# A change to a kernel

A Trainium2 kernel in raw Bass. Each change is traced through the code before it is run; then its result is given, and at the end why.

## The inputs

From the reference program:

~~~python
D_MODEL = 1024
BATCH = 1
SEQ = 512
DEPTH = 1
CHUNK = 64
N_META = 16
Q_BLOCK = 128
EPS = 1e-6
ROPE_THETA = 10000.0
CONV_W = 256
CONV_K = 3
MLA_HEADS = 8
QK_NOPE = 64
QK_ROPE = 32
QK_HEAD = QK_NOPE + QK_ROPE
V_HEAD = 64
MLA_W = MLA_HEADS * V_HEAD
Q_RANK = 256
KV_RANK = 128
RET_HEADS = 4
RET_HEAD = 64
RET_W = RET_HEADS * RET_HEAD
D_MIX = CONV_W + MLA_W + RET_W
IN_SPLITS = (CONV_W, CONV_W, CONV_W, CONV_W, Q_RANK, KV_RANK, QK_ROPE, MLA_W, RET_W, RET_W, RET_W, RET_W)
D_IN = int(np.sum(IN_SPLITS))
IN_OFFSETS = tuple(int(o) for o in np.cumsum(IN_SPLITS)[:-1])
MIX_WIDTH = D_MODEL
ATTN_WIDTH = MIX_WIDTH // 2
CONV_WIDTH = MIX_WIDTH - ATTN_WIDTH
HEAD_DIM = 64
N_HEADS = ATTN_WIDTH // HEAD_DIM
DILATED_PATTERNS = ((128, 1), (512, 4), (2048, 16))
CONV_KERNEL = 31
N_EXPERTS = 16
CAPACITY_FACTOR = 2
D_FF_EXPERT = 2816
NEG_INF = -1e30
IN_COLS = 3 * ATTN_WIDTH + 2 * CONV_WIDTH
_drawn_inputs = setup_inputs
def setup_inputs(seed=0):
    out = dict(first_inputs(seed))
    for name, value in second_inputs(seed + 1).items():
        if name != "x":
            out[name + "_2"] = value
    return out
def setup_inputs(seed=0):
    import zlib
    import numpy as np
    out = dict(_drawn_inputs(seed))
    spreads = {}
    factors = {'conv_b': 5.803,
     'q_a_norm': 8.0,
     'kv_a_norm': 6.714,
     'q_norm': 8.0,
     'k_norm': 8.0,
     'ret_norm': 3.117,
     'norm1_g_2': 4.703,
     'q_norm_g_2': 8.0,
     'k_norm_g_2': 8.0,
     'conv_dw_b_2': 5.858,
     'conv_ln_g_2': 13.539,
     'conv_ln_b_2': 8.0,
     'norm2_g_2': 4.129}
    for name, (base, spread) in spreads.items():
        noise = np.random.default_rng([zlib.crc32(name.encode()), seed]).standard_normal(out[name].shape)
        drawn = base * np.exp(spread * noise) if base else spread * noise
        out[name] = __import__('jax').numpy.asarray(drawn.astype(out[name].dtype))
    for name, factor in factors.items():
        out[name] = (out[name] * factor).astype(out[name].dtype)
    return out
~~~

## The kernel

This version passes the check below. Parts that the changes do not touch are left out, as marked.

~~~python
from contextlib import ExitStack
import numpy as np
import concourse.bass as bass
from concourse import mybir
F32 = mybir.dt.float32
U32 = mybir.dt.uint32
ALU = mybir.AluOpType
ACT = mybir.ActivationFunctionType
AX = mybir.AxisListType
P = 128
D = 1024
KD = D // P
S = 512
NT = S // P
META = 16
LT = S + META
# ... lines 17 to 39 left out
RH2 = FJ * D
# ... lines 41 to 44 left out
XOFF = WS + 2 * WSLOT
PRE_AT = XOFF + NT * D
SMALL = PRE_AT + FF
TURNS = [2, 3, 1, 0]
PRM = {}
# ... lines 50 to 76 left out
        self.arena, self.at, self.end = arena, at, end
# ... lines 78 to 91 left out
def build(nc, x, meta, wd, w_uq, w_ukv, w_router, w1, w3, w2, prm, ident_d, tab_d, iota_d, mask_d, out):
    with ExitStack() as ctx:
        A = ctx.enter_context(nc.sbuf_tensor("arena", [P, TOTAL], F32))
        PS = ctx.enter_context(nc.psum_tensor("PS", [P, 8, 512], F32))
        PF = PS[:, :, :].rearrange("p b c -> p (b c)")
        def sem(name):
            return ctx.enter_context(nc.semaphore(name))
        X = A[:, XOFF:XOFF + NT * D].rearrange("p (t d) -> p t d", t=NT)
        sm = Carve(A, SMALL, TOTAL)
        ident = sm(P)
        prm_s = sm(NPRM)
        wr = sm(KD * E).rearrange("p (k e) -> p k e", k=KD)
        iota = sm(S + NT)
        iota_row, iota_tok = iota[:, 0:S], iota[:, S:S + NT]
        ones = sm(1)
        eps = sm(1)
        stat = sm(9)
        rstd = sm(9)
        newt = sm(16)
        var = sm(16)
        ms = [sm(16), sm(16)]
        rs = [sm(16), sm(16)]
        nmax = sm(4)
        lsum = sm(32)
        krs = sm(5)
        linv = sm(32)
        TB = sm.at
        tab = sm(NTAB)
        def prm_c(name, i=0, n=1):
            a, _ = PRM[name]
            return prm_s[:, a + i:a + i + n]
        def tab_c(name):
            a, n = TAB[name]
            return tab[:, a:a + n]
        mcc, mss, rcc, rss = (tab_c(n).rearrange("p (t c) -> p t c", t=5) for n in ("mcc", "mss", "rcc", "rss"))
        bcc, bss = (tab_c(n).rearrange("p (t c) -> p t c", t=4) for n in ("bcc", "bss"))
        dec = tab_c("dec").rearrange("p (h c) -> p h c", h=RH)
        cm = tab_c("cm")
        ret_ones = tab_c("rones")
        c1 = Carve(A, 0, WS)
        UT = c1(KD * LT).rearrange("p (k c) -> p k c", k=KD)
# ... lines 133 to 139 stand in the diff
        CKVT = c1(LT)
        MZ = c1(NT * 512)
        RQT = c1(2 * S).rearrange("p (j c) -> p j c", j=2)
        RKT = c1(2 * LT).rearrange("p (j c) -> p j c", j=2)
        RV = c1(5 * 256)
        UP0 = c1.at
        SRZ = c1(1024)
        XM = SRZ
        CU1 = c1(2 * (S + 2)).rearrange("p (b c) -> p b c", b=2)
        CG = c1(1028)[:, 0:1024].rearrange("p (b c) -> p b c", b=2)
        UPW = A[:, UP0:UP0 + 2 * 768 + 1024]
        CGF = CG.rearrange("p b c -> p (b c)")
        KR, KRQ, KRT = (CGF[:, 512 + 160 * i:672 + 160 * i].rearrange("p (t c) -> p t c", t=5) for i in range(3))
        QK0 = c1.at
        QTOK = [c1(768), c1(768)]
        KTOK = [c1(768), c1(768)]
        V1 = c1(5 * 512)
        QT = c1(MH * S).rearrange("p (h c) -> p h c", h=MH)
        KT = c1(MH * LT).rearrange("p (h c) -> p h c", h=MH)
        rq_a, rq_b = (c1(4 * 32).rearrange("p (t c) -> p t c", t=4) for _ in range(2))
        rk_a, rk_b = (c1(5 * 32).rearrange("p (t c) -> p t c", t=5) for _ in range(2))
        RT1, RT2 = c1(512), c1(512)
        SCR = c1(1024)
        SD = [A[:, QK0:QK0 + 1792], BUFA[:, 0:1792], A[:, c1.at - 2048:c1.at - 256], A[:, BUFA_AT + 1792:BUFA_AT + 3584]]
        SCZ = A[:, QK0 + 1792:QK0 + 2816]
        RSQ = [BUFA[:, 0:512], BUFA[:, 512:1024]]
        RVAR = [BUFA[:, 1024:1536], BUFA[:, 1536:2048]]
        RFAC = [A[:, QK0:QK0 + 512], A[:, QK0 + 512:QK0 + 1024]]
        RTMP = A[:, QK0 + 1024:QK0 + 1536]
        PB = [BUFA[:, LT * i:LT * (i + 1)] for i in range(4)] + [A[:, QK0 + LT * i:QK0 + LT * (i + 1)] for i in range(2)]
        PT = [a.rearrange("p (f c) -> p f c", f=2) for a in (A[:, QK0 + 2 * LT:QK0 + 2 * LT + 1024], SCR)]
        PM0 = QK0 + 2 * LT + 1024
        PM = [A[:, PM0 + P * i:PM0 + P * (i + 1)] for i in range(2)]
        PTM = A[:, PM0 + 256:PM0 + 384]
        VM = A[:, PM0 + 384:PM0 + 896]
        KRG = c1(160).rearrange("p (t c) -> p t c", t=5)
# ... lines 176 to 178 left out
        U2 = [U2f[:, 0:D], U2f[:, D:2 * D]]
# ... lines 180 to 186 left out
        QT2, KT2 = (c2(4 * S).rearrange("p (j c) -> p j c", j=4) for _ in range(2))
        SM = [A[:, 512 * i:512 * (i + 1)] for i in range(6)]
        PT2 = c2(1024).rearrange("p (f c) -> p f c", f=2)
        tq_a, tq_b, tk_a, tk_b = (c2(4 * 64).rearrange("p (t c) -> p t c", t=4) for _ in range(4))
# ... lines 191 to 194 left out
        RG += [c2(RW) for _ in range(2)]
# ... lines 196 to 200 left out
        H2N = A[:, WS + WSLOT:WS + WSLOT + NT * D].rearrange("p (t d) -> p t d", t=NT)
# ... lines 202 to 210 left out
        JUNK = A[:, cb_g:cb_g + D]
        YE = cb(512)
        XT = cb(512)
        H2TF = cb(D)
# ... lines 215 to 217 left out
        CNT = cb(4 * NT).rearrange("p (t c) -> p t c", t=NT)
        RANK = cb(NT)
        AFF, AEX = (cb(NT * E).rearrange("p (t e) -> p t e", t=NT) for _ in range(2))
        AUXE = cb(2 * NT).rearrange("p (t c) -> p t c", t=NT)
        IDG = cb(2)
        NMX, ESUM, EINV = cb(NT), cb(NT), cb(NT)
        WSL = [A[:, WS + i * WSLOT:WS + (i + 1) * WSLOT] for i in range(2)]
        names = """cst_in tab_in gp_ready ustat u_ready ut_psum ut_ready lat_psum sq_ready lat_ready stat_psum lat_exp
# ... lines 226 to 235 left out
        x_in = [sem(f"x_in{i}") for i in range(5)]
        ws_in = [sem(f"ws_in{i}") for i in range(2)]
# ... lines 238 to 241 left out
            return n - sum(n > m for m in PRE) if first else n - len(PRE)
        ws_level, level = [], [0, 0]
        for g, (_, parts) in enumerate(GROUPS):
            level[g % 2] += 16 * len(parts)
            ws_level.append(level[g % 2])
        released = {0: ("lat_psum", 4), 1: ("mz_psum", 4), 2: ("e_psum", 5), 3: ("e_psum", 12), 4: ("f_psum", 4),
                    5: ("f_psum", 8), 6: ("op_psum", 7), 7: ("op_psum", 8), 8: ("f2_psum", 4), 9: ("f2_psum", 8),
                    10: ("z_psum", 4), 11: ("z_psum", 8), 12: ("z_psum", 12)}
        def group(g):
            n = sum(c for _, c in GROUPS[g][1])
            return WSL[g % 2][:, 0:KD * n].rearrange("p (k c) -> p k c", k=KD)
        def score_banks(i):
            t = TURNS[i // MH]
            return [2 * (i % 2), 2 * (i % 2) + 1] if t == NT - 1 else [i % 2] if t == 0 else [i % 4]
        def score_free(i):
            return max([j + 1 for j in range(i) if set(score_banks(j)) & set(score_banks(i))], default=0)
        def out_bank(q):
            return q - 2 if q in (2, 3) else 2 + q % 2
        def toks(t):
            return (t * P, P) if t < NT else (S, META)
        def ucol(t):
            return META + t * P if t < NT else 0
        UTX, UTM = UT[:, :, META:LT], UT[:, :, 0:META]
        block = ctx.enter_context(nc.Block())
        @block.sync
        def _(sp):
            def load_group(g):
                if g >= 2:
                    name, v = released[g - 2]
                    sp.wait_ge(s[name], v)
                at = 0
                for c, n in GROUPS[g][1]:
                    sp.dma_start(group(g)[:, :, at:at + n],
                                 wd[GROUPS[g][0]].rearrange("(k p) c -> p k c", p=P)[:, :, c:c + n]).then_inc(ws_in[g % 2], 16)
                    at += n
            sp.dma_start(X[:, 0, :], x[0:P, :]).then_inc(x_in[0], 16)
# ... lines 278 to 289 stand in the diff
            sp.dma_start(iota, iota_d).then_inc(s["tab_in"], 16)
            sp.dma_start(QT[QH:QH + NT], mask_d[:, 0:S].unsqueeze(1).to_broadcast([NT, MH, S])).then_inc(s["tab_in"], 16)
            sp.dma_start(KT[QH:QH + NT], mask_d[:, S:S + LT].unsqueeze(1).to_broadcast([NT, MH, LT])).then_inc(s["tab_in"], 16)
            def spread(b):
                sp.wait_ge(s["gp_ready"], 3)
                sp.wait_ge(s["cu_done"], b + 1)
                for i in range(4):
                    for d in range(SH):
                        sp.dma_start(RG[4 * b + i][CG_W * d:CG_W * (d + 1), :],
                                     CU2[CG_W * i:CG_W * (i + 1), b, d:d + RW]).then_inc(rg_in[b], 16)
            for g in range(2, 11):
                load_group(g)
            spread(0), spread(1)
            load_group(11)
            spread(2), spread(3)
            for g in range(12, len(GROUPS)):
                load_group(g)
            sp.wait_ge(s["yt2_evac"], 4)
            sp.wait_ge(s["y2_done"], 4)
            w1v = w1.rearrange("e (k p) f -> e k p f", p=P)
            w3v = w3.rearrange("e (k p) f -> e k p f", p=P)
            w2v = w2.rearrange("e (h p j) d -> e h p (j d)", h=2, p=P)
            def chunk(e, n):
                if n < KD:
                    return w1v[e, n]
                if n < 2 * KD:
                    return w3v[e, n - KD]
                h, q = (n - 2 * KD) // 4, (n - 2 * KD) % 4
                return w2v[e, h][:, q * FF:(q + 1) * FF]
            def expert_loads(e, first):
                for n in range(CHUNKS):
                    i = place(n, first)
                    if first and n == PRE[0]:
                        continue
                    if first and i == SLOTS - 2:
                        sp.wait_ge(s["op2_psum"], 8)
                        sp.dma_start(PRE_IN[0], chunk(0, PRE[0])).then_inc(pre_in[0], 16)
                    if first and n == PRE[1]:
                        sp.dma_start(PRE_IN[1], chunk(0, n)).then_inc(pre_in[1], 16)
                        continue
                    if first and i >= SLOTS:
                        sp.wait_ge(s["ring_used"], n - SLOTS - (1 if n - SLOTS - len(PRE) < PRE[0] else 0))
                    if not first:
                        sp.wait_ge(s["ring_used"], e * CHUNKS + n - SLOTS + 1)
                    sp.dma_start(RING[i % SLOTS], chunk(e, n)).then_inc(ring_in[i % SLOTS], 16)
            expert_loads(0, True)
            with sp.Fori(1, E) as e:
                expert_loads(e, False)
            for n in range(2 * NT):
                sp.wait_ge(s["sc_add"], (E - 1) * 2 * NT + n + 1)
                t, d = n // 2, n % 2
                sp.dma_start(out[t * P:(t + 1) * P, d * 512:(d + 1) * 512], X[:, t, d * 512:(d + 1) * 512]).then_inc(s["out_done"], 16)
            sp.wait_ge(s["out_done"], 16 * 2 * NT)
        @block.gpsimd
        def _(gp):
# ... lines 345 to 347 left out
            gp.memset(stat, 1.0)
            gp.memset(rstd, 1.0)
# ... lines 350 to 354 left out
            gp.wait_ge(s["cst_in"], 32)
# ... lines 356 to 362 left out
            gp.tensor_scalar(REP[0:META, :].rearrange("p (h m) -> p h m", h=MH), ident[0:META, 0:META].unsqueeze(1).to_broadcast([META, MH, META]),
# ... lines 364 to 369 left out
            gp.tensor_tensor(tk_a, bcc, gain("k2", 64, 4), ALU.mult)
            gp.tensor_tensor(tk_b, bss, gain("k2s", 64, 4), ALU.mult)
            own.settle()
            own(gp.tensor_scalar(tq_a, tq_a, HD ** -0.5, None, ALU.mult))
            own(gp.tensor_scalar(tq_b, tq_b, HD ** -0.5, None, ALU.mult))
            own.settle()
            gp.memset(LN_ONES, 1.0 / S)
            gp.memset(CU2[:, :, 0:PAD], 0.0)
            gp.memset(CU2[:, :, PAD + S:CW], 0.0).then_inc(s["gp_ready"], 1)
            for b in range(4):
                if b == 2:
                    gp.wait_ge(s["ut_psum"], 5 + NT)
                w = prm_c("dw", b * NQ * SH, NQ * SH).unsqueeze(2).to_broadcast([P, NQ * SH, CG_W])
                pat = prm_c("pat", 0, CG_W).unsqueeze(1).to_broadcast([P, NQ * SH, CG_W])
                gp.tensor_tensor(DWD[b].rearrange("p (n c) -> p n c", c=CG_W), w, pat, ALU.mult).then_inc(s["dwd_ready"], 1)
            def add_blocks(src, ready):
                for j in range(1, 4):
                    gp.wait_ge(s[ready], j + 1)
                    i = gp.tensor_tensor(LA, src[:, 0, :] if j == 1 else LA, src[:, j, :], ALU.add)
                    if j < 3:
                        own(i)
                        own.settle()
                i.then_inc(s["ln_sum"], 1)
            add_blocks(CA, "cv_done")
            gp.wait_ge(s["mean_psum"], 1)
            add_blocks(LSQ, "lsq_done")
        @block.scalar
        def _(act):
            own = Own(act, s["act_own"])
            def rsqrt_seed(y, sums, inv_n):
                own(act.activation(y, sums, ACT.Ln, bias=eps[0:y.shape[0], :], scale=inv_n))
                own.settle()
                return act.activation(y, y, ACT.Exp, scale=-0.5)
            act.preload_act_table_set("natural_log_exp_and_others")
            act.wait_ge(s["gp_ready"], 1)
            for t in range(5):
# ... lines 406 to 414 stand in the diff
                act.wait_ge(s["lat_psum"], b + 1)
                src = PS[:, 4 + b, :] if b < 3 else PS[:, 7, 0:META]
                act.activation(SQ[:, b * 512:b * 512 + src.shape[1]], src, ACT.Square).then_inc(s["sq_ready"], 1)
            act.wait_ge(s["ut_ready"], 5)
            act.wait_ge(s["stat_psum"], 1)
            own(act.activation(rstd[:, 0:4], PS[:, 7, 32:36], ACT.Ln, bias=eps, scale=1.0 / 256))
            own(act.activation(rstd[:, 4:8], PS[:, 7, 36:40], ACT.Ln, bias=eps, scale=1.0 / 128))
            own(act.activation(rstd[0:META, 8:9], PS[0:META, 7, 40:41], ACT.Ln, bias=eps[0:META, :], scale=1.0 / 128))
            own.settle()
            act.activation(rstd, rstd, ACT.Exp, scale=-0.5).then_inc(s["lat_exp"], 1)
            for t in range(NT):
                act.wait_ge(s["mz_psum"], t + 1)
                if t >= 2:
                    act.wait_ge(s["mz_free"], t - 1)
                act.activation(SCR[:, (t % 2) * 512:(t % 2) * 512 + 512], PS[:, t % 2, :], ACT.Exp, scale=-1.0).then_inc(s["mz_exp"], 1)
            act.wait_ge(s["lat_rstd"], 1)
            def evac(t):
                _, n = toks(t)
                act.wait_ge(s["qk_psum"], t + 1)
                if t >= 2:
                    act.wait_ge(s["kT_psum"], t - 1)
                if t >= 1:
                    act.wait_ge(s["ms_ready"], t)
                if t < NT:
                    q = PS[:, 3:5, 0:384]
                    act.activation(QTOK[t % 2].rearrange("p (b c) -> p b c", b=2), q, ACT.Copy, scale=rstd[:, t:t + 1])
                    act.activation(QSQ[:, 0:768].rearrange("p (b c) -> p b c", b=2), q, ACT.Square, scale=rstd[:, t:t + 1])
                kv = PF[0:n, 5 * 512:7 * 512].rearrange("p (h c) -> p h c", h=MH)
                r = rstd[0:n, 4 + t:5 + t]
                act.activation(KTOK[t % 2][0:n, :].rearrange("p (h c) -> p h c", h=MH)[:, :, 0:NOPE], kv[:, :, 0:NOPE], ACT.Copy, scale=r)
                act.activation(QSQ[0:n, 768:1280].rearrange("p (h c) -> p h c", h=MH), kv[:, :, 0:NOPE], ACT.Square, scale=r)
                act.activation(V1[0:n, t * 512:(t + 1) * 512].rearrange("p (h c) -> p h c", h=MH), kv[:, :, NOPE:128], ACT.Copy,
                               scale=r).then_inc(s["qk_evac"], 1)
            def head_stats(t):
                _, n = toks(t)
                act.wait_ge(s["ms_ready"], t + 1)
# ... lines 451 to 470 left out
            for t in range(5):
                _, n = toks(t)
# ... lines 473 to 495 left out
            def ret_square(j):
                act.wait_ge(s["ro_psum"], j + 1)
                act.activation(RSQ[j], PS[:, 6 + j, :], ACT.Square).then_inc(s["ro_sq"], 1)
# ... lines 499 to 502 left out
            def probs(i):
                t = TURNS[i // MH]
                b = score_banks(i)[0]
                n = (t + 1) * P + META
# ... lines 507 to 509 left out
                act.activation(PB[i % 6][:, 0:n], PF[:, b * 512:b * 512 + n], ACT.Exp, bias=nmax[:, i % 4:i % 4 + 1],
                               accum_out=lsum[:, i:i + 1]).then_inc(s["p_done"], 1)
# ... lines 512 to 523 left out
            for k, t in enumerate(TURNS):
                act.wait_ge(s["xo_done"], 2 * k + 2)
                if k >= 2:
                    act.wait_ge(s["ut_psum"], 5 + k - 1)
                own(act.activation(U2[k % 2], X[:, t, :], ACT.Square, accum_out=stat[:, t:t + 1]))
                own.settle()
                rsqrt_seed(rstd[:, t:t + 1], stat[:, t:t + 1], 1.0 / D).then_inc(s["ustat"], 1)
# ... lines 531 to 544 left out
            for i in range(2 * NT):
# ... lines 546 to 548 left out
                act.activation(XSQ, PS[:, 4 + i % 4, :], ACT.Square).then_inc(s["z_sq"], 1)
# ... lines 550 to 555 left out
                if i == 4:
                    for j in range(4):
                        act.wait_ge(s["cen_done"], j + 1)
                        act.activation(LSQ[:, j, :], CA[:, j, :], ACT.Square).then_inc(s["lsq_done"], 1)
# ... lines 560 to 582 left out
            def probs2(i):
                act.wait_ge(s["nm2_ready"], i + 1)
                act.activation(SM[i % 6], SM[i % 6], ACT.Exp, scale=-1.0, bias=nmax[:, i % 4:i % 4 + 1],
                               accum_out=lsum[:, i:i + 1]).then_inc(s["p2_done"], 1)
# ... lines 587 to 605 left out
            def h2n_out(t):
                act.activation(H2N[:, t, :], X[:, t, :], ACT.Copy, scale=rstd[:, t:t + 1]).then_inc(s["h2n_ready"], 1)
            for t in range(NT):
# ... lines 609 to 612 left out
                own(act.activation(JUNK, X[:, t, :], ACT.Square, accum_out=stat[:, t:t + 1]))
                own.settle()
                rsqrt_seed(rstd[:, t:t + 1], stat[:, t:t + 1], 1.0 / D).then_inc(s["ustat"], 1)
                act.wait_ge(s["lg_sub"], t + 1)
                act.activation(AEX[:, t, :], PS[:, 7, t * E:(t + 1) * E], ACT.Exp, scale=rstd[:, t:t + 1], bias=NMX[:, t:t + 1],
                               accum_out=ESUM[:, t:t + 1]).then_inc(s["lg_exp"], 1)
# ... lines 619 to 627 left out
                act.activation(S1, PF[:, 0:FH], ACT.Silu).then_inc(s["s1_done"], 1)
                if not last_one:
                    gather_copy(e + 1)
                act.wait_ge(s["ht_psum"], e + 1)
                act.activation(HT[:, 0:4, :], PF[:, 0:4 * P].rearrange("p (j c) -> p j c", j=4), ACT.Copy).then_inc(s["ht_evA"], 1)
            gather_copy(0)
            expert(0, True, False)
            with act.Fori(1, E - 1) as e:
                expert(e, False, False)
            expert(E - 1, False, True)
        @block.vector
        def _(dve):
            own = Own(dve, s["dve_own"])
            def refine(y, sums, inv_n, have_v=None, signal=None):
                n, w = y.shape
                v, a = var[0:n, 0:w], newt[0:n, 0:w]
                if have_v is None:
                    own(dve.tensor_scalar(v, sums, inv_n, EPS, ALU.mult, ALU.add))
                own(dve.tensor_tensor(a, y, y, ALU.mult))
                own.settle()
                own(dve.scalar_tensor_tensor(a, a, -0.5, v, ALU.mult, ALU.mult))
                own.settle()
                i = dve.scalar_tensor_tensor(y, a, 1.5, y, ALU.add, ALU.mult)
                if signal:
                    i.then_inc(s[signal], 1)
                else:
                    own(i)
                    own.settle()
            def bc(ap, n):
                return ap.unsqueeze(2).to_broadcast([ap.shape[0], ap.shape[1], n])
            def rows(ap, h):
                return ap.unsqueeze(1).to_broadcast([ap.shape[0], h, ap.shape[1]])
            dve.wait_ge(s["gp_ready"], 1)
            dve.wait_ge(s["cst_in"], 32)
            for t in range(6):
                if t < 5:
# ... lines 664 to 671 stand in the diff
                    for f in range(2):
                        i = dve.tensor_tensor(UT[:, 4 * f:4 * f + 4, ucol(t - 1):ucol(t - 1) + n],
                                              PS[:, 2 * ((t - 1) % 2) + f, :].rearrange("p (k c) -> p k c", k=4)[:, :, 0:n],
                                              bc(prm_c("lnw", 4 * f, 4), n), ALU.mult)
                    i.then_inc(s["ut_ready"], 1)
            for b in range(4):
                dve.wait_ge(s["sq_ready"], b + 1)
                if b < 2:
                    i = dve.tensor_scalar(CQT[:, b * S:(b + 1) * S], PS[:, 4 + b, :], prm_c("qan", b), None, ALU.mult)
                elif b == 2:
                    i = dve.tensor_scalar(CKVT[:, 0:S], PS[:, 6, :], prm_c("kvan"), None, ALU.mult)
                else:
                    i = dve.tensor_scalar(CKVT[:, S:LT], PS[:, 7, 0:META], prm_c("kvan"), None, ALU.mult)
                i.then_inc(s["lat_ready"], 1)
            dve.wait_ge(s["kr_psum"], 1)
            dve.wait_ge(s["gp_ready"], 2)
            own(dve.tensor_copy(KR[:, 0:4, :], PS[:, 2, 0:128].rearrange("p (t c) -> p t c", t=4)))
            dve.tensor_copy(KR[0:META, 4, :], PS[0:META, 2, 128:160]).then_inc(s["kr_copied"], 1)
            dve.wait_ge(s["kr_copied"], 1)
            own(dve.tensor_tensor(KRQ, KR, KR, ALU.mult))
            own.settle()
            own(dve.tensor_reduce(krs, KRQ, AX.X, ALU.add))
            own.settle()
            own(dve.tensor_tensor(KRQ[:, :, 0:16], KR[:, :, 16:32], rk_b[:, :, 0:16], ALU.mult))
            own(dve.tensor_tensor(KRQ[:, :, 16:32], KR[:, :, 0:16], rk_b[:, :, 16:32], ALU.mult))
            own(dve.tensor_tensor(KRT, KR, rk_a, ALU.mult))
            own.settle()
            own(dve.tensor_tensor(KRG, KRQ, KRT, ALU.add))
            dve.wait_ge(s["lat_exp"], 1)
            own(dve.tensor_scalar(var[:, 0:4], PS[:, 7, 32:36], 1.0 / 256, EPS, ALU.mult, ALU.add))
            own(dve.tensor_scalar(var[:, 4:8], PS[:, 7, 36:40], 1.0 / 128, EPS, ALU.mult, ALU.add))
            own(dve.tensor_scalar(var[0:META, 8:9], PS[0:META, 7, 40:41], 1.0 / 128, EPS, ALU.mult, ALU.add))
            refine(rstd, None, None, have_v=True, signal="lat_rstd")
            def silu(e, z, dst):
                own(dve.tensor_scalar(e, e, 1.0, None, ALU.add))
                own.settle()
# ... lines 708 to 713 left out
            def reduce_heads(t):
                _, n = toks(t)
# ... lines 716 to 719 left out
                own(dve.tensor_reduce(m[0:n, 8:16], QSQ[0:n, 768:1280].rearrange("p (h c) -> p h c", h=MH), AX.X, ALU.add))
                if t < NT:
                    own(dve.tensor_reduce(m[:, 0:8], QSQ[:, 0:768].rearrange("p (h c) -> p h c", h=MH), AX.X, ALU.add))
                own.settle()
                dve.tensor_scalar(m[0:n, 8:16], m[0:n, 8:16], krs[0:n, t:t + 1], None, ALU.add).then_inc(s["ms_ready"], 1)
            def apply_heads(t):
                _, n = toks(t)
# ... lines 727 to 747 left out
            def kT_out(t):
                _, n = toks(t)
                kc = META + t * P if t < NT else 0
# ... lines 751 to 755 left out
            def rotate(t):
                _, n = toks(t)
# ... lines 758 to 765 left out
                src = PS[0:n, b, o:512].rearrange("p (h c) -> p h c", h=h)
                t1 = RT1[0:n, o:512].rearrange("p (h c) -> p h c", h=h)
                t2 = RT2[0:n, o:512].rearrange("p (h c) -> p h c", h=h)
                own(dve.tensor_tensor(t1, src, rows(rcc[0:n, t, :], h), ALU.mult))
                own(dve.tensor_tensor(t2[:, :, 0:32], src[:, :, 32:64], rows(rss[0:n, t, 0:32], h), ALU.mult))
                dve.tensor_tensor(t2[:, :, 32:64], src[:, :, 0:32], rows(rss[0:n, t, 32:64], h), ALU.mult).then_inc(s["e_free"], 1)
# ... lines 772 to 787 left out
            def ret_decay(i):
# ... lines 789 to 794 left out
                else:
                    ins = dve.tensor_tensor(SD[h][0:META, 1280:1792], PS[0:META, i % 2, :], dec[0:META, h, META:LT], ALU.mult)
# ... lines 797 to 858 left out
            def row_max(i):
                t, b = TURNS[i // MH], score_banks(i)[0]
                n = (t + 1) * P + META
# ... lines 862 to 864 left out
                dve.tensor_reduce(nmax[:, i % 4:i % 4 + 1], PF[:, b * 512:b * 512 + n], AX.X, ALU.max, negate=True).then_inc(s["nm_ready"], 1)
            def norm_p(n):
                c = (TURNS[n // 4] + 1) * P + META
# ... lines 868 to 871 left out
                for f in range(2):
                    h = (2 * n + f) % MH
                    p = PB[(2 * n + f) % 6]
                    dve.tensor_scalar(PM[n // 4 % 2][:, h * META:(h + 1) * META], p[:, 0:META], li[:, f:f + 1], None, ALU.mult)
                    i = dve.tensor_scalar(p[:, META:c], p[:, META:c], li[:, f:f + 1], None, ALU.mult)
# ... lines 877 to 905 left out
            def residual(q):
                t, n = TURNS[q // 2], q % 2
                dve.wait_ge(s["op_psum"], q + 1)
                xs = X[:, t, n * 512:(n + 1) * 512]
                dve.tensor_tensor(xs, xs, PS[:, out_bank(q), :], ALU.add).then_inc(s["xo_done"], 1)
            def norm_row(k):
                t = TURNS[k]
                dve.wait_ge(s["ustat"], 5 + k + 1)
                refine(rstd[:, t:t + 1], stat[:, t:t + 1], 1.0 / D)
                dve.tensor_scalar(U2[k % 2], X[:, t, :], rstd[:, t:t + 1], None, ALU.mult).then_inc(s["u_ready"], 1)
            def rowT_out(k):
                c = TURNS[k] * P
                dve.wait_ge(s["ut_psum"], 5 + k + 1)
# ... lines 919 to 922 left out
                i.then_inc(s["ut_ready"], 1)
# ... lines 924 to 951 left out
            for i in range(2 * NT):
# ... lines 953 to 957 left out
                dve.tensor_reduce(ms[i % 2][:, 0:8], XSQ.rearrange("p (h c) -> p h c", h=H2), AX.X, ALU.add).then_inc(s["z_ms"], 1)
# ... lines 959 to 994 left out
            def row_max2(i):
# ... lines 996 to 1001 left out
                dve.tensor_tensor_reduce(out=SM[i % 6], in0=PS[:, 2 * (i // 2 % 2) + i % 2, :], in1=cm[:, S - P - t * P:2 * S - P - t * P], scale=-1.0,
                                         scalar=3.0e38, op0=ALU.add, op1=ALU.min, accum_out=nmax[:, i % 4:i % 4 + 1]).then_inc(s["nm2_ready"], 1)
# ... lines 1004 to 1017 left out
            def residual2(i):
                t, n = i // 2, i % 2
                dve.wait_ge(s["op2_psum"], i + 1)
                xs = X[:, t, n * 512:(n + 1) * 512]
# ... lines 1022 to 1028 left out
            def row_rstd(t):
                dve.wait_ge(s["ustat"], 9 + t + 1)
                refine(rstd[:, t:t + 1], stat[:, t:t + 1], 1.0 / D)
            def logit_max(t):
                dve.wait_ge(s["lg_psum"], t + 1)
                own(dve.tensor_reduce(NMX[:, t:t + 1], PS[:, 7, t * E:(t + 1) * E], AX.X, ALU.max, negate=True))
                own.settle()
                dve.tensor_tensor(NMX[:, t:t + 1], NMX[:, t:t + 1], rstd[:, t:t + 1], ALU.mult).then_inc(s["lg_sub"], 1)
# ... lines 1037 to 1042 left out
            def count(t, c, bank, c0, c1, op, value, into):
                return dve.tensor_scalar(into[:, 0:c1 - c0], PS[:, bank, c0:c1], value[:, t, :], None, op, ALU.add, accum_out=CNT[:, t, c:c + 1])
            def count_equal(t, bank, value, into):
                return dve.scalar_tensor_tensor(into[:, 0:P], PS[:, bank, t * P:(t + 1) * P], value[:, t, :], TRI, ALU.is_equal, ALU.mult,
                                                accum_out=CNT[:, t, 2:3])
# ... lines 1048 to 1053 left out
            def count_last_tile(e, bank, value):
# ... lines 1055 to 1061 left out
                dve.tensor_reduce(RANK, CNT, AX.X, ALU.add).then_inc(s["rank_done"], 1)
# ... lines 1063 to 1096 left out
            def rank(e):
# ... lines 1098 to 1101 left out
                for t in range(NT - 1):
                    count_early(t, 7, AUXE[:, :, 1:2], [H2TF[:, 0:S], H2TF[:, S:D], G][t])
# ... lines 1104 to 1108 left out
                                  ALU.mult).then_inc(s["xe_ready"], 1)
            def slots_out(e):
                dve.wait_ge(s["idg_psum"], e + 1)
                dve.tensor_copy(IDG, PS[:, 7, 0:2]).then_inc(s["idg_ready"], 1)
            def expert(e, last_one):
                if not last_one:
                    rank(e + 1)
                dve.wait_ge(s["s1_done"], e + 1)
                dve.wait_ge(s["ring_used"], e * CHUNKS + 2 * KD)
                dve.tensor_tensor(HH, S1, PF[:, 3 * 512:3 * 512 + FH], ALU.mult).then_inc(s["hh_done"], 1)
                dve.wait_ge(s["idg_ready"], e + 1)
                dve.tensor_scalar(G, iota_row, IDG[:, 0:1], IDG[:, 1:2], ALU.is_equal, ALU.mult).then_inc(s["gates_ready"], 1)
                dve.wait_ge(s["ht_psum"], e + 1)
                dve.tensor_copy(HT[:, 4:FJ, :], PF[:, 4 * P:FH].rearrange("p (j c) -> p j c", c=P)).then_inc(s["ht_evD"], 1)
                if not last_one:
                    gather_out(e + 1)
                dve.wait_ge(s["ring_used"], (e + 1) * CHUNKS)
                dve.tensor_copy(YE, PS[:, 6, :]).then_inc(s["ye_ready"], 1)
                if not last_one:
                    dve.wait_ge(s["gates_ready"], e + 1)
                    slots_out(e + 1)
                for n in range(2 * NT):
                    t, d = n // 2, n % 2
                    dve.wait_ge(s["sc_psum"], e * (2 * NT) + n + 1)
                    xs = X[:, t, d * 512:(d + 1) * 512]
                    dve.tensor_tensor(xs, xs, PS[:, [3, 4, 5, 7][n % 4], :], ALU.add).then_inc(s["sc_add"], 1)
            gather_out(0)
            slots_out(0)
            with dve.Fori(0, E - 1) as e:
                expert(e, False)
            expert(E - 1, True)
        @block.tensor
        def _(pe):
            def project(dst, lhs, rhs, inc=None, v=None):
                for k in range(KD):
                    i = pe.matmul(dst, lhs(k), rhs(k), start=k == 0, stop=k == KD - 1)
# ... lines 1145 to 1164 stand in the diff
            for t in range(5):
                c, n = toks(t)
                i = project(PS[0:n, 2, 32 * t:32 * t + 32], lambda k: UT[:, k, ucol(t):ucol(t) + n], lambda k: w1g[:, k, 0:32])
            i.then_inc(s["kr_psum"], 1)
            pe.wait_ge(s["sq_ready"], 4)
            pe.wait_ge(s["lat_ready"], 4)
            pe.wait_ge(s["gp_ready"], 1)
            for t in range(NT):
                for b in range(2):
                    pe.matmul(PS[:, 7, 32 + t:33 + t], SQ[:, b * 512 + t * P:b * 512 + (t + 1) * P], ones, start=b == 0, stop=b == 1)
            for t in range(5):
                c, n = toks(t)
                i = pe.matmul(PS[0:n, 7, 36 + t:37 + t], SQ[:, 1024 + c:1024 + c + n], ones, start=True, stop=True)
            i.then_inc(s["stat_psum"], 1)
            for t in range(NT):
                if t >= 2:
                    pe.wait_ge(s["mz_free"], t - 1)
                project(PS[:, t % 2, :], lambda k: w1g[:, k, 32 + t * P:32 + (t + 1) * P], lambda k: UTX[:, k, :], "mz_psum")
            pe.wait_ge(s["tab_in"], 112)
            def up(t):
                c, n = toks(t)
                if t >= 1:
                    pe.wait_ge(s["qk_evac"], t)
                if t < NT:
                    for f in range(2):
                        for b in range(2):
                            pe.matmul(PS[:, 3 + f, 0:384], CQT[:, b * S + c:b * S + c + P], UPW[:, b * 768 + f * 384:b * 768 + (f + 1) * 384],
                                      start=b == 0, stop=b == 1)
                for f in range(2):
                    i = pe.matmul(PS[0:n, 5 + f, :], CKVT[:, c:c + n], UPW[:, 1536 + f * 512:1536 + (f + 1) * 512], start=True, stop=True)
                i.then_inc(s["qk_psum"], 1)
            def turn_q(t):
                pe.wait_ge(s["q_ready"], t + 1)
                pe.wait_ge(s["rrT_evac"], t) if t >= 1 else pe.wait_ge(s["mz_free"], 4)
                for h in range(MH):
                    i = pe.transpose(PS[0:QH, h // 4, (h % 4) * P:(h % 4 + 1) * P], QTOK[t % 2][:, h * QH:(h + 1) * QH], ident)
                i.then_inc(s["qT_psum"], 1)
            def turn_k(t):
# ... lines 1203 to 1205 left out
                for h in range(MH):
                    i = pe.transpose(PS[0:QH, h // 4, (h % 4) * P:(h % 4) * P + n], KTOK[t % 2][0:n, h * QH:(h + 1) * QH], ident[0:n, 0:n])
                i.then_inc(s["kT_psum"], 1)
            def ret_in(i):
# ... lines 1210 to 1212 left out
                if i in (0, 5):
                    pe.wait_ge(ws_in[g % 2], ws_level[g])
# ... lines 1215 to 1222 left out
                wg = group(g)
                b = [2, 7][i % 2]
                if i >= 10:
                    j = i - 10
                    project(PS[:, b, :], lambda k: wg[:, k, 256 + j * P:256 + (j + 1) * P], lambda k: UTX[:, k, :], "e_psum")
                elif i >= 5:
                    project(PS[0:n, b, 0:256], lambda k: UT[:, k, c:c + n], lambda k: wg[:, k, 0:256], "e_psum")
                elif t < NT:
                    project(PS[:, b, :], lambda k: UT[:, k, c:c + n], lambda k: wg[:, k, :], "e_psum")
                else:
                    project(PS[0:n, b, 256:512], lambda k: UT[:, k, c:c + n], lambda k: wg[:, k, 256:512], "e_psum")
            def turn_ret(t):
# ... lines 1235 to 1237 left out
                for j in range(0 if t < NT else 2, 4):
                    i = pe.transpose(PS[:, 0, j * P:j * P + n], RT1[0:n, j * P:(j + 1) * P], ident[0:n, 0:n])
# ... lines 1240 to 1255 left out
            def ret_out(j):
                pe.wait_ge(s["ret_s"], 10 * j + 10)
                pe.wait_ge(s["e_free"], 6 + j)
                for b in range(5):
                    for f in range(2):
# ... lines 1261 to 1264 left out
                        else:
                            i = pe.matmul(PS[64 * f:64 * f + 64, 6 + j, :], RV[0:META, 1024 + h * 64:1088 + h * 64], SD[h][0:META, 1280:1792],
# ... lines 1267 to 1272 left out
            def scores(i):
                t, h, b = TURNS[i // MH], i % MH, score_banks(i)[0]
                n = (t + 1) * P + META
# ... lines 1276 to 1283 left out
            def conv_project(n, k):
                wg = group(4 + n // 4)
                blk = (n % 2) * 256 + ((n % 4) // 2) * P
                if n >= 4:
                    for h in range(2):
                        i = pe.matmul(PS[:, 2 + 2 * (n % 2) + h, 0:LH], wg[:, k, blk:blk + P], UT[:, k, META - 2 + h * LH:META - 2 + (h + 1) * LH],
                                      start=k == 0, stop=k == KD - 1)
                else:
                    i = pe.matmul(PS[:, n + 2, :], wg[:, k, blk:blk + P], UTX[:, k, :], start=k == 0, stop=k == KD - 1)
# ... lines 1293 to 1299 left out
            for n in range(8):
                if n % 4 == 0:
                    pe.wait_ge(ws_in[(4 + n // 4) % 2], ws_level[4 + n // 4])
# ... lines 1303 to 1323 left out
            def turn_p(n):
# ... lines 1325 to 1328 left out
                for f in range(2):
                    p = PB[(2 * n + f) % 6]
                    for b in range(t + 1):
                        i = pe.transpose(PS[:, 4 + f, b * P:(b + 1) * P], p[:, META + b * P:META + (b + 1) * P], ident)
                if n % 4 == 3:
                    pe.wait_ge(s["yo_free"], k) if k >= 1 else pe.wait_ge(s["ptm_evac"], 1)
                    i = pe.transpose(PS[:, 6 + (k + 1) % 2, 0:P], PM[k % 2], ident)
# ... lines 1336 to 1357 left out
            pe.matmul(PS[:, 7, :], REP[0:META, :], V1[0:META, NT * 512:(NT + 1) * 512], start=True, stop=True)
            def out_project(q, k0, k1):
                t, n = TURNS[q // 2], q % 2
                if q < 2 and k0 == 0:
                    pe.wait_ge(ws_in[(6 + n) % 2], ws_level[6 + n])
# ... lines 1363 to 1366 left out
                wg = group(6 + n)
# ... lines 1368 to 1395 left out
            def turn_row(k):
                pe.wait_ge(s["u_ready"], 5 + k + 1)
                if k >= 2:
                    pe.wait_ge(s["ut_ready"], 5 + k - 1)
                for m in range(KD):
                    i = pe.transpose(PS[:, 4 + 2 * (k % 2) + m // 4, (m % 4) * P:(m % 4 + 1) * P], U2[k % 2][:, m * P:(m + 1) * P], ident)
                i.then_inc(s["ut_psum"], 1)
# ... lines 1403 to 1411 left out
            def conv_in2(j, f, c0, c1):
                g, blk = 8 + j // 2, f * 256 + (j % 2) * P
                if f == 0 and j % 2 == 0 and c1 == S:
                    pe.wait_ge(ws_in[g % 2], ws_level[g])
                wg = group(g)
                i = project(PS[:, (2 * j + f) % 4, c0:c1], lambda k: wg[:, k, blk:blk + P], lambda k: UT2[:, k, c0:c1])
                if c0 == 0:
                    i.then_inc(s["f2_psum"], 1)
            pe.wait_ge(s["ut_ready"], 5 + NT - 1)
# ... lines 1421 to 1424 left out
            pe.wait_ge(s["ut_ready"], 5 + NT)
# ... lines 1426 to 1431 left out
            def turn_z(i):
# ... lines 1433 to 1437 left out
                for j in range(4):
                    ins = pe.transpose(PS[:, i % 2, j * P:(j + 1) * P], XT1[:, j * P:(j + 1) * P], ident)
# ... lines 1440 to 1460 left out
            for i in range(3 * NT):
                g, t = 10 + i // NT, i % NT
                if t == 0:
                    pe.wait_ge(ws_in[g % 2], ws_level[g])
# ... lines 1465 to 1470 left out
                wg = group(g)
                project(PS[:, 4 + i % 4, :], lambda k: UT2[:, k, t * P:(t + 1) * P], lambda k: wg[:, k, :], "z_psum")
# ... lines 1473 to 1483 left out
            def turn_p2(n):
# ... lines 1485 to 1487 left out
                for f in range(2):
                    for b in range(NT):
                        ins = pe.transpose(PS[:, 4 + f, b * P:(b + 1) * P], SM[(2 * n + f) % 6][:, b * P:(b + 1) * P], ident)
# ... lines 1491 to 1503 left out
            def out_project2(i, k0, k1):
                t, n = i // 2, i % 2
                if t == 0 and k0 == 0:
                    pe.wait_ge(ws_in[(13 + n) % 2], ws_level[13 + n])
# ... lines 1508 to 1511 left out
                wg = group(13 + n)
# ... lines 1513 to 1532 left out
            def router_turn(t, f):
# ... lines 1534 to 1536 left out
                for k in range(4 * f, 4 * f + 4):
                    i = pe.transpose(PS[:, 4 + f, (k % 4) * P:(k % 4 + 1) * P], X[:, t, k * P:(k + 1) * P], ident)
# ... lines 1539 to 1545 left out
            def turn_own(t, bank):
                return pe.transpose(PS[:, bank, t * P:(t + 1) * P], AB[:, t, :], ident)
# ... lines 1548 to 1565 left out
            def keep_busy(n):
                for _ in range(n):
                    pe.matmul(PS[:, 3, 0:256], ident, X[:, 0, 0:256], start=True, stop=True)
# ... lines 1569 to 1590 left out
            def gather_turn(e):
                pe.wait_ge(s["xt_ready"], e + 1)
                for j in range(4):
                    i = pe.transpose(PS[:, 7, j * P:(j + 1) * P], XT[:, j * P:(j + 1) * P], ident)
# ... lines 1595 to 1609 left out
            def expert(e, first, last_one):
# ... lines 1611 to 1630 left out
                for j in range(FJ):
                    i = pe.transpose(PF[:, j * P:(j + 1) * P], HHJ[:, j, :], ident)
# ... lines 1633 to 1667 left out
def _tables():
# ... lines 1669 to 1675 left out
    pos1 = np.stack([META + t * P + p for t in range(NT)] + [p], 1)
# ... lines 1677 to 1697 left out
    mask[:, S + META:] = np.where((c // P == b) & (c % P >= 64), NEG, 0.0)
    return tab, iota, mask
def kernel(**inputs):
# ... lines 1701 to 1735 left out
    put("own", np.arange(P)[:, None] // META == np.arange(MH)[None, :])
    put("retc", np.concatenate([v["ret_norm"][0]] * 2)[:, None])
    tab, iota, mask = _tables()
    arrays = {
        "x": v["x"][0], "meta": v["meta_tokens"], "w_in": v["w_in"][0], "w_out": v["w_out"][0], "w_in_2": v["w_in_2"],
        "w_out_2": v["w_out_2"], "w_uq": v["w_uq"][0], "w_ukv": v["w_ukv"][0], "w_router": v["w_router_2"],
        "w1": v["w1_2"], "w3": v["w3_2"], "w2": v["w2_2"], "prm": prm, "ident": np.eye(P, dtype=f), "tab": tab, "iota": iota, "mask": mask,
# ... lines 1743 to 1746 left out
    out = nc.dram_tensor("out_x", (S, D), F32, kind="ExternalOutput").ap()
    build(nc, d["x"], d["meta"], {k: d[k] for k in ("w_in", "w_out", "w_in_2", "w_out_2")}, d["w_uq"], d["w_ukv"], d["w_router"],
          d["w1"], d["w3"], d["w2"], d["prm"], d["ident"], d["tab"], d["iota"], d["mask"], out)
    r = run_bass_kernel_spmd(nc, [arrays], core_ids=[0])
    return r.results[0]["out_x"].reshape(1, S, D)
~~~

## The check

Each version is built for the chip and then run in the instruction-level simulator with its race detector on. The run must end, and the outputs must be finite and agree with the reference within bounds. A version can fail by a data race, a semaphore race, a deadlock, NaN or inf, wrong values, a read of memory that it has not written, or a refusal by the build. The simulator fills memory that was never written with NaN and refuses most reads of bytes that still belong to an earlier tile. The race detector takes semaphore waits and drains, with what follows from them, as order. Queue order serves between TensorE's matmuls and transposes, except in the row-tile case below; on another engine it does not order a compute instruction's write after an earlier compute instruction's read, whatever the distance. It also counts as data races, when nothing orders them, two engines on one PSUM bank and 32-partition quadrant, reads included; two matmuls from different row tiles of one tiling mode into one bank and quadrant; and two Pool instructions in which different Q7 cores both read or both write the same 16 partitions, the cores being counted from each operand's start partition. A wait on an engine's compute instruction covers its earlier compute instructions. Most reads of SBUF or PSUM bytes last written under another tensor's name are refused, padding included.

## Change 1, to the kernel above

~~~diff
--- before.py
+++ after.py
@@ -133,7 +133,8 @@
         YT = A[:, 0:KD * S].rearrange("p (k c) -> p k c", k=KD)
         BUFA_AT = c1.at
         BUFA = c1(2400)
-        U = [BUFA[:, 0:D], BUFA[:, D:2 * D]]
+        DIAG = [BUFA[:, 0:P], BUFA[:, P:2 * P]]
+        XSQR = BUFA[:, 2 * P:2 * P + D]
         SQ = BUFA[:, 0:1552]
         QSQ = BUFA[:, 0:1280]
         CQT = c1(2 * S)
@@ -278,12 +279,13 @@
             sp.dma_start(ident, ident_d).then_inc(s["cst_in"], 16)
             sp.dma_start(prm_s, prm).then_inc(s["cst_in"], 16)
             for t in range(1, NT):
+                if t == NT - 1:
+                    load_group(0)
                 sp.dma_start(X[:, t, :], x[t * P:(t + 1) * P, :]).then_inc(x_in[t], 16)
             sp.dma_start(XM[0:META, :], meta).then_inc(x_in[4], 16)
-            load_group(0)
             sp.dma_start(tab, tab_d).then_inc(s["tab_in"], 16)
             load_group(1)
-            sp.wait_ge(s["u_ready"], 5)
+            sp.wait_ge(s["ut_psum"], 5)
             sp.dma_start(UPW[:, 0:1536].rearrange("p (k c) -> p k c", k=2), w_uq.rearrange("(k p) c -> p k c", p=P)).then_inc(s["tab_in"], 16)
             sp.dma_start(UPW[:, 1536:2560], w_ukv).then_inc(s["tab_in"], 16)
             sp.dma_start(wr, w_router.rearrange("(k p) e -> p k e", p=P)).then_inc(s["tab_in"], 16)
@@ -406,9 +408,7 @@
                 _, n = toks(t)
                 src = X[:, t, :] if t < NT else XM[0:META, :]
                 act.wait_ge(x_in[t], 16)
-                if t >= 2:
-                    act.wait_ge(s["ut_psum"], t - 1)
-                own(act.activation(U[t % 2][0:n, :], src, ACT.Square, accum_out=stat[0:n, t:t + 1]))
+                own(act.activation(XSQR[0:n, :], src, ACT.Square, accum_out=stat[0:n, t:t + 1]))
                 own.settle()
                 rsqrt_seed(rstd[0:n, t:t + 1], stat[0:n, t:t + 1], 1.0 / D).then_inc(s["ustat"], 1)
             for b in range(4):
@@ -664,8 +664,7 @@
                     _, n = toks(t)
                     dve.wait_ge(s["ustat"], t + 1)
                     refine(rstd[0:n, t:t + 1], stat[0:n, t:t + 1], 1.0 / D)
-                    src = X[:, t, :] if t < NT else XM[0:META, :]
-                    dve.tensor_scalar(U[t % 2][0:n, :], src, rstd[0:n, t:t + 1], None, ALU.mult).then_inc(s["u_ready"], 1)
+                    dve.tensor_scalar(DIAG[t % 2][0:n, 0:n], ident[0:n, 0:n], rstd[0:n, t:t + 1], None, ALU.mult).then_inc(s["u_ready"], 1)
                 if t >= 1:
                     c, n = toks(t - 1)
                     dve.wait_ge(s["ut_psum"], t)
@@ -1145,20 +1144,29 @@
                 if inc:
                     i.then_inc(s[inc], 1)
                 return i
-            pe.wait_ge(s["cst_in"], 32)
-            for t in range(5):
+            pe.wait_ge(x_in[0], 16)
+            for _ in range(7):
+                pe.matmul(PS[:, 7, 0:256], X[:, 0, 0:P], X[:, 0, 0:256], start=True, stop=True)
+            w = group(0)
+            def turn_in(t):
                 _, n = toks(t)
+                src = X[:, t, :] if t < NT else XM[0:META, :]
                 pe.wait_ge(s["u_ready"], t + 1)
                 if t >= 2:
                     pe.wait_ge(s["ut_ready"], t - 1)
                 for k in range(KD):
-                    i = pe.transpose(PS[:, 2 * (t % 2) + k // 4, (k % 4) * P:(k % 4) * P + n], U[t % 2][0:n, k * P:(k + 1) * P], ident[0:n, 0:n])
+                    i = pe.matmul(PS[:, 2 * (t % 2) + k // 4, (k % 4) * P:(k % 4) * P + n], src[:, k * P:(k + 1) * P], DIAG[t % 2][0:n, 0:n],
+                                  start=True, stop=True)
                 i.then_inc(s["ut_psum"], 1)
+            def latents(b, f):
+                project(PS[:, 4 + b, f * 256:(f + 1) * 256], lambda k: w[:, k, b * P:(b + 1) * P], lambda k: UTX[:, k, f * 256:(f + 1) * 256],
+                        "lat_psum" if f == 1 else None)
+            turn_in(0), turn_in(1), turn_in(2)
+            pe.wait_ge(ws_in[0], ws_level[0])
+            pe.wait_ge(s["ut_ready"], 2)
+            latents(0, 0), turn_in(3), turn_in(4), latents(1, 0), latents(2, 0)
             pe.wait_ge(s["ut_ready"], 5)
-            pe.wait_ge(ws_in[0], ws_level[0])
-            w = group(0)
-            for b in range(3):
-                project(PS[:, 4 + b, :], lambda k: w[:, k, b * P:(b + 1) * P], lambda k: UTX[:, k, :], "lat_psum")
+            latents(0, 1), latents(1, 1), latents(2, 1)
             project(PS[:, 7, 0:META], lambda k: w[:, k, 2 * P:3 * P], lambda k: UTM[:, k, :], "lat_psum")
             pe.wait_ge(ws_in[1], ws_level[1])
             w1g = group(1)
~~~

### Trace

1. The hunks in order.
- Views: `U` goes. `DIAG` takes BUFA columns 0:128 and 128:256, and `XSQR` takes 256:1280, inside the 2400 of `BUFA`; `SQ` (0:1552) and `QSQ` overlap both.
- SP loads: `load_group(0)` moves ahead of the DMA of X tile 3, and the gate on UPW becomes `ut_psum` 5 instead of `u_ready` 5.
- ACT: squares go to `XSQR`, and the wait on `ut_psum` t-1 goes.
- DVE: `DIAG[t % 2]` = ident times rstd replaces the normalised row.
- PE: the `cst_in` wait goes. Seven warm-up matmuls write bank 7 columns 0:256. Transposes become matmuls against DIAG in banks 0-3. The latents are split into two halves of 256 columns in banks 4-6, interleaved with `turn_in`.

2. Arithmetic of the new matmul. It gives lhsT.T @ rhs, with lhsT = `src[:, k * P:(k + 1) * P]` ([n,128]) and rhs = DIAG [n,n]. Output is [128,n]: column c is row c of x times rstd[c], which is what the old transpose of U gave. For t = 4, n = 16: lhsT [16,128], rhs [16,16], output 128 partitions by 16 columns. The evacuation reads `[:, :, 0:n]`, so only written columns are read. Operands are fp32 in SBUF starting at partition 0 and the output is fp32 in one bank, so all are legal. Off-diagonal zeros multiply finite x.

3. Does DIAG hold written bytes? DVE writes `DIAG[t % 2][0:n, 0:n]` from `ident`. DVE has `dve.wait_ge(s["cst_in"], 32)`, and the two printed `cst_in` DMAs total 32, so ident and prm have both landed. The scalar rstd comes from `refine` without a signal, which ends in `own.settle()`, so the same-engine read after write is fenced.

4. Is DIAG overwritten while PE reads it? At t = 2 DVE writes DIAG[0], last read by turn_in(0). DVE's trip t = 1 already ran `dve.wait_ge(s["ut_psum"], t)` with value 1, met by the last matmul of turn_in(0). At t = 3, trip 2 waited for 2, covering turn_in(1). At t = 4, trip 3 waited for 3, covering turn_in(2). The write after write on DIAG follows the same chain, since PE had waited on `u_ready`.

5. ACT without its `ut_psum` wait. Can XSQR hurt anything? Its columns 256:1280 are disjoint from DIAG, and no printed line reads it. Successive squares into it are separated by `own.settle()`. The stat and rstd columns differ for each t, so ACT may run ahead of DVE without touching a column DVE is refining.

6. SQ then overlaps DIAG. ACT writes SQ[:,0:512] after `act.wait_ge(s["lat_psum"], b + 1)`. The first `lat_psum` comes from latents(0,1), issued after turn_in(4). PE matmuls complete in program order, as the Trainium skill states on its tensor engine page, so every DIAG read is over. DVE's DIAG writes are ordered through PE's wait for `u_ready` 5. The rewrite of rstd by ACT still follows `act.wait_ge(s["ut_ready"], 5)`, which covers DVE's reads of it as scalars.

7. Has X arrived when PE reads it? turn_in(t) waits for `u_ready` t+1, from DVE after `ustat` t+1, from ACT after `x_in[t]` 16. The chain holds for XM at t = 4 too. The warm-up reads only X tile 0, after `pe.wait_ge(x_in[0], 16)`, a full DMA count. PE's later use of ident is ordered after DVE's `cst_in` wait through `u_ready`.

8. XM lies under UPW (`XM = SRZ`, at UP0). PE is now a reader of XM, later than `u_ready` 5. SP's gate is `ut_psum` 5, posted by the last matmul of turn_in(4). ACT's read of XM is covered through ustat and u_ready. The old gate would have been too early; the new one closes it.

9. Run of the semaphores.
- DVE: DIAG0 gives u_ready 1, DIAG1 gives 2; ut_psum 1, ut_ready 1; DIAG0 gives u_ready 3; ut_psum 2, ut_ready 2; DIAG1 gives 4; ut_psum 3, ut_ready 3.
- PE: turn_in(2) needs u_ready 3 and ut_ready 1. Then ws_in[0] and ut_ready 2, latents(0,0). turn_in(3) needs 4 and 2; turn_in(4) needs 5 and 3. DVE writes the last DIAG in trip 4 before it waits for ut_psum 4, so u_ready 5 comes.
- SP: group 0 has no release wait, X tile 3 and meta follow on the queue, and group 1 and tab precede the new gate. The gate needs only turn_in(4), which needs ws_in[0], already issued. Nothing waits in a ring.

The `tab_in` count stays 7 * 16 = 112.

10. PSUM banks 0-3. turn_in(2) rewrites banks 0 and 1 after ut_ready 1; turn_in(3) rewrites 2 and 3 after ut_ready 2; turn_in(4) takes 0 and 1 after ut_ready 3. Each covers the evacuation of the previous occupant. The kr projection into bank 2 follows the ut_ready 5 wait.

11. Banks 4-6 and the split halves. Does start on the second half destroy the first? As the Trainium skill has it for PSUM, the flag clears bits over the bank, not data. Half 0 of a bank finishes all eight k before half 1 of that bank starts, so no open group loses its bits. In order: (0,0), (1,0), (2,0), then (0,1), (1,1), (2,1). Unwritten columns keep their sums.

12. Tokens for the halves. f = 0 reads UTX columns 0:256, which are tiles 0 and 1, covered by ut_ready 2. f = 1 reads tiles 2 and 3 after ut_ready 5. `lat_psum` is incremented only for f == 1, three times, plus the META projection: 4, which agrees with `released[0]`. ACT opens bank 4+b only when both halves exist, and DVE follows on sq_ready.

13. Bank 7 warm-up. Output of 256 columns fits one bank. The META projection then starts a group over columns 0:16 on the same engine, in order. The first reader shown is ACT after lat_psum 4, and the stat columns 32:41 are rewritten with start=True before being read. Row tiles: K = 16 starts at row 0, and no shifted tile appears in these banks.

14. Remaining names. `w` is bound before `latents` is called, and the calls happen at once. Whether a left-out line still uses `U` cannot be seen. turn_row's offset of 5 in `u_ready` is unchanged, since five increments remain.

15. Weighing. No fault is found. The riskiest new access is PE's read of XM beside the UPW load, closed by `sp.wait_ge(s["ut_psum"], 5)`; next is DIAG reuse, closed by DVE's `ut_psum` waits. The residual risk is in unseen lines. A pass is forecast.

Verdict before the run: it passes the check (chance of passing: 92 in 100).

### Result

The version passed the check. It also gave the right result on a Trainium2 chip.

## Why change 1 passed

A near version failed with a data race:

~~~text
RaceCondition: Single-core race (core 0)
READ(arena) without proper synchronization with prior op WRITE(arena) that updates tab_in to 32, but this READ only waited on tab_in >= 0. The prior op is SDMA packets on HWDGE queue of SP (qSPDynamicHW) engines 0,1,2,3,4,5,6,7,8,9,10,11,12,13,14,15 (#10 on engine 0).
Prior Instruction I-63 :  SP DMACopy wait:S[u_ready]>=5 out=[dt.float32@arena_set+13584:[[56784, 128], [768, 2], [1, 768]]] in=[dt.float32@in_w_uq_set:[[768, 128], [98304, 2], [1, 768]]] queue=qSPDynamicHW mode=Copy oob_is_err=True cce_op=AluOpType.bypass single_packet=False ant_dge_precooked=True  update:S[tab_in]+=16
[cut]
~~~

From that version to this one:

~~~diff
--- before.py
+++ after.py
@@ -286,5 +286,5 @@
             sp.dma_start(tab, tab_d).then_inc(s["tab_in"], 16)
             load_group(1)
-            sp.wait_ge(s["u_ready"], 5)
+            sp.wait_ge(s["ut_psum"], 5)
             sp.dma_start(UPW[:, 0:1536].rearrange("p (k c) -> p k c", k=2), w_uq.rearrange("(k p) c -> p k c", p=P)).then_inc(s["tab_in"], 16)
             sp.dma_start(UPW[:, 1536:2560], w_ukv).then_inc(s["tab_in"], 16)
~~~

The likeliest break was the meta row. `XM = SRZ` starts at `UP0`, and so does `UPW`. The w_uq DMA writes `UPW[:, 0:1536]` on 128 partitions, so it covers `XM[0:META, :]`, 16 partitions by 1024 columns.

Before the change DVE was the last reader of `XM`: it wrote `U` from it and posted `u_ready` 5. SP's gate on `u_ready` 5 was enough, because PE read `U`. Now `u_ready` 5 says only that the fifth `DIAG` is written; `turn_in(4)` then reads `XM` as the stationary operand. The line `sp.wait_ge(s["ut_psum"], 5)` waits for the last matmul of that turn.

The near version kept `u_ready`. Its message names I-63, `wait:S[u_ready]>=5`, with input `in_w_uq_set`, as the unordered write. `tab_in` 32 is the table's 16 plus this DMA's 16. The reader is cut; it is likely a `turn_in(4)` matmul, since only the gate differs. The rule, from the code and the message: a load over a buffer that compute instructions read must be ordered after the last of those reads. `DIAG` reuse is closed by DVE's `ut_psum` waits.

The trace in hindsight. Step 8 decided it: it named PE as the new reader of `XM`, called the old gate too early and named the `ut_psum` 5 gate that closes it (step 15 quotes the line), which the near version's race confirms. Recounted: `tab_in` is 7 × 16 = 112, `lat_psum` reaches 3 + 1 = 4, `ut_psum` and `u_ready` reach 5 each in this stage, and `XSQR` spans 256:1280 beside `DIAG` at 0:256. Step 14 left open whether an unseen line still uses `U`; the passing build and run settle that no such line stops this version. The pass on the chip also bears out the start flags on half banks in step 11, for this order of groups.

To carry over. When a scaling step moves from an elementwise engine into a matmul, the source buffer gains a later reader on TensorE; check that every load or write reusing that buffer waits on the matmul's semaphore instead of the old reader's.
